# A change to a kernel

A Trainium2 kernel in raw Bass. Each change is traced through the code before it is run; then its result is given, and at the end why.

## The inputs

From the reference program:

~~~python
D_MODEL = 1024
BATCH = 1
SEQ = 256
DEPTH = 2
GRID_W = 64
CTX_LEN = 256
N_MIXERS = 2
EPS = 1e-6
MLA_HEADS = 16
Q_LORA = 512
KV_LORA = 256
QK_NOPE = 64
QK_ROPE = 32
V_HEAD = 64
ROPE_THETA = 10000.0
Q_BLOCK = 128
SSD_EXPAND = 2
SSD_INNER = SSD_EXPAND * D_MODEL
SSD_HEADDIM = 64
SSD_HEADS = SSD_INNER // SSD_HEADDIM
SSD_GROUPS = 4
SSD_STATE = 128
SSD_CONV = 5
SSD_CONV_DIM = SSD_INNER + 2 * SSD_GROUPS * SSD_STATE
SSD_IN_DIM = SSD_INNER + SSD_CONV_DIM + 2 * SSD_HEADS
CHUNK = 128
FFN_HIDDEN = ((8 * D_MODEL // 3 + 255) // 256) * 256
kernel_name = "hybrid_mla_ssd_diffusion_block"
_drawn_inputs = setup_inputs
def setup_inputs(seed: int = 0) -> dict:
    key = jax.random.key(seed)
    ks = jax.random.split(key, 32)
    NA = (DEPTH + 1) // 2
    NB = DEPTH // 2
    f32 = jnp.float32
    nrm = lambda k, shape, s: jax.random.normal(k, shape, f32) * s
    gain = lambda k, shape: 1.0 + 0.02 * jax.random.normal(k, shape, f32)
    dt0 = jnp.exp(jax.random.uniform(ks[22], (NB, 2, SSD_HEADS), f32, math.log(1e-3), math.log(1e-1)))
    return {
        "x": nrm(ks[0], (BATCH, SEQ, D_MODEL), 1.0),
        "c": nrm(ks[1], (BATCH, D_MODEL), 1.0),
        "ctx": nrm(ks[2], (BATCH, CTX_LEN, D_MODEL), 1.0),
        "c_ctx": nrm(ks[3], (D_MODEL,), 1.0),
        "ada_w": nrm(ks[4], (DEPTH, D_MODEL, 6 * D_MODEL), D_MODEL ** -0.5),
        "ada_b": nrm(ks[5], (DEPTH, 6 * D_MODEL), 0.02),
        "norm_mix": gain(ks[6], (DEPTH, D_MODEL)),
        "norm_ffn": gain(ks[7], (DEPTH, D_MODEL)),
        "ffn_w1": nrm(ks[8], (DEPTH, D_MODEL, FFN_HIDDEN), D_MODEL ** -0.5),
        "ffn_w3": nrm(ks[9], (DEPTH, D_MODEL, FFN_HIDDEN), D_MODEL ** -0.5),
        "ffn_w2": nrm(ks[10], (DEPTH, FFN_HIDDEN, D_MODEL), FFN_HIDDEN ** -0.5),
        "mla_w_in": nrm(ks[11], (NA, D_MODEL, Q_LORA + KV_LORA + QK_ROPE), D_MODEL ** -0.5),
        "mla_q_norm": gain(ks[12], (NA, Q_LORA)),
        "mla_w_uq": nrm(ks[13], (NA, Q_LORA, MLA_HEADS * (QK_NOPE + QK_ROPE)), Q_LORA ** -0.5),
        "mla_kv_norm": gain(ks[14], (NA, KV_LORA)),
        "mla_w_ukv": nrm(ks[15], (NA, KV_LORA, MLA_HEADS * (QK_NOPE + V_HEAD)), KV_LORA ** -0.5),
        "mla_w_o": nrm(ks[16], (NA, MLA_HEADS * V_HEAD, D_MODEL), (MLA_HEADS * V_HEAD) ** -0.5),
        "ssd_w_in": nrm(ks[17], (NB, D_MODEL, SSD_IN_DIM), D_MODEL ** -0.5),
        "ssd_conv_w": nrm(ks[18], (NB, SSD_CONV, SSD_CONV_DIM), SSD_CONV ** -0.5),
        "ssd_conv_b": nrm(ks[19], (NB, SSD_CONV_DIM), 0.02),
        "ssd_dt_bias": dt0 + jnp.log(-jnp.expm1(-dt0)),
        "ssd_a_log": jnp.log(jax.random.uniform(ks[20], (NB, 2, SSD_HEADS), f32, 1.0, 16.0)),
        "ssd_d": gain(ks[21], (NB, SSD_HEADS)),
        "ssd_norm": gain(ks[23], (NB, SSD_INNER)),
        "ssd_w_o": nrm(ks[24], (NB, SSD_INNER, D_MODEL), SSD_INNER ** -0.5),
        "final_norm": gain(ks[25], (D_MODEL,)),
    }
def setup_inputs(seed=0):
    import zlib
    import numpy as np
    out = dict(_drawn_inputs(seed))
    spreads = {}
    factors = {'norm_mix': 4.543,
     'norm_ffn': 2.882,
     'mla_q_norm': 8.0,
     'mla_kv_norm': 8.0,
     'ssd_conv_b': 25.156,
     'ssd_d': 64.0,
     'ssd_norm': 36.174,
     'final_norm': 8.308}
    for name, (base, spread) in spreads.items():
        noise = np.random.default_rng([zlib.crc32(name.encode()), seed]).standard_normal(out[name].shape)
        drawn = base * np.exp(spread * noise) if base else spread * noise
        out[name] = __import__('jax').numpy.asarray(drawn.astype(out[name].dtype))
    for name, factor in factors.items():
        out[name] = (out[name] * factor).astype(out[name].dtype)
    return out
~~~

## The kernel

This version passes the check below. Parts that the changes do not touch are left out, as marked.

~~~python
import numpy as np
D = 1024
CTX = 256
LAT = 256
TOK = CTX + LAT
KD = D // 128
HEADS = 16
ROPE = 32
QKD = 96
KQ = 512 // 128
KKV = 256 // 128
HID = 2816
KH = HID // 128
SH = 32
GH = 8
GROUPS = 4
GW = GH * 64
INNER = 2048
KI = INNER // 128
EPS = 1e-6
GRID_W = 64
PAR = {}
_at = 0
for _name, _n in (("c", 8), ("cctx", 8), ("ada_b", 96), ("norm_mix", 16), ("norm_ffn", 16), ("q_norm", 4),
                  ("kv_norm", 2), ("conv_w", 120), ("conv_b", 24), ("ssd_norm", 16), ("final", 8)):
    PAR[_name] = _at
    _at += _n
NPAR = _at
TAB = {"ident": 0, "gt": 128, "lt": 256, "le": 384, "ge": 512, "swap": 640, "cos": 768, "sin": 1024}
NTAB = 1280
IN = 0
VB = IN + KD
HP = VB + 2
WO = HP + 16
F0 = WO + 8
G0 = F0 + 2 * KH
BC = G0 + 3 * KD
DT = BC + 8
XS = DT + 1
ZS = XS + 16
SO = ZS + 16
F1 = SO + 2 * KD
G1 = F1 + 2 * KH
NBLK = G1 + 3 * KD
ADA0 = 16
# ... lines 46 to 52 stand in the diff
X_BANK = (5, 6, 7, 0)
PT_BANK = (5, 6, 2)
def g0(m):
    return G0 + 3 * m
def block_cols():
    cols = [1024] * NBLK
    for n in range(IN, IN + KD):
        cols[n] = 896
    for n in range(HP, HP + 16):
        cols[n] = 512
    cols[DT] = 512
    return cols
COLS = block_cols()
# ... lines 66 to 72 stand in the diff
SPLIT = {3: (5, 6, 7), 4: (7,)}
NB = [sum(k for v, k in enumerate(NORM_K[:w]) if v not in SPLIT and v != 2) for w in range(len(NORM_K) + 1)]
DONE = [len([v for v in range(w) if v not in SPLIT]) for w in range(len(NORM_K) + 1)]
def pooled(w):
    return NORM_K[w] - len(SPLIT[w]) if w in SPLIT else NORM_K[w] - 1
USED = [len([v for v in range(w) if v not in (0, 5) and v not in SPLIT]) for w in range(len(NORM_K) + 1)]
SQ = [sum(pooled(v) if v in SPLIT else NORM_K[v] for v in range(w) if v not in (0, 5)) for w in range(len(NORM_K) + 1)]
SHARED = (0, 6)
ACC = [6, 6, 6, 6, 3, 6, 6, 6]
ODD = [sum(NORM_K[v] // 2 for v in range(w) if v in SHARED) for w in range(len(NORM_K) + 1)]
NORM_BANK = [6, 7, 6, 6, 6, 6, 6, 6]
SQ_AT = {(3, 5): 2, (3, 6): 3, (3, 7): 4, (4, 7): 2}
HALF = ((1, 0, CTX), (0, CTX, TOK))
ADD1, ADD2, ADD3, ADD4 = 11, 20, 28, 36
def z_bank(t):
    return 4 + t % 2 if t < 4 else 5
SO_ORDER = [(m, 0) for m in range(4)] + [(m, 1) for m in range(4)] + [(m, r) for m in range(4, 8) for r in range(2)]
C_BANK = (6, 7, 0, 1)
def conv_bank(t):
    return X_BANK[t % 4] if t >= 8 else C_BANK[t - 4] if t >= 4 else (0, 1, 4, 5)[t]
def conv_block(t):
    return BC + t if t < 8 else XS + t - 8
def conv_splits(t):
    first = ([BC + 4, BC + 5], [BC + 6, BC + 7], [DT], [XS], [XS + 1], [XS + 2], [XS + 3], [])
    return first[t] if t < 8 else [XS + t - 4]
SO_BANK = (0, 1, 2, 3, 5, 7, 4, 0)
STATE_TILES = (((0, 0), (1, 2), (2, 4)), ((0, 1), (1, 3), (3, 5)))
def late(t, k):
    return t >= k if isinstance(t, int) else True
def program(nc, a, out):
    import concourse.bass as bass
    from concourse import mybir
    from contextlib import ExitStack
    f32, f32r = mybir.dt.float32, mybir.dt.float32r
    ALU, ACT, AX = mybir.AluOpType, mybir.ActivationFunctionType, mybir.AxisListType
    MUL, ADD, SUB = ALU.mult, ALU.add, ALU.subtract
    ds = bass.ds
    with ExitStack() as fixed:
        def sb(name, shape, dt=f32, stack=fixed):
            return stack.enter_context(nc.sbuf_tensor(name, shape, dt))
        def sem(name):
            return fixed.enter_context(nc.semaphore(name))
# ... lines 115 to 138 left out
            cgh, cgl = (sb(f"c_gained_{p}", [128, KKV, TOK], f32r, ph) for p in ("hi", "lo"))
        with ExitStack() as ph:
            Hmh, Hml = (sb(f"mla_h_{p}", [128, KD, TOK], f32r, ph) for p in ("hi", "lo"))
            Oh, Ol = Hmh, Hml
            cq = sb("cq", [128, KKV, TOK], f32, ph)
            vec_mla = sb("vec_weights", [128, 2, 1024], f32, ph)
            prod_mla = sb("vec_products", [128, 1024], f32, ph)
            kf = sb("k_heads", [128, 4, TOK], f32, ph)
            cnh, cnl = (sb(f"c_normed_{p}", [128, KQ + KKV, TOK], f32r, ph) for p in ("hi", "lo"))
# ... lines 148 to 159 left out
            H0h, H0l = (sb(f"ffn0_h_{p}", [128, KD, TOK], f32r, ph) for p in ("hi", "lo"))
            U0h, U0l = (sb(f"ffn0_hidden_{p}", [128, KH, TOK], f32r, ph) for p in ("hi", "lo"))
# ... lines 162 to 167 left out
                H1h, H1l = (sb(f"ssd_h_{p}", [128, KD, TOK], f32r, ph2) for p in ("hi", "lo"))
# ... lines 169 to 177 left out
                Hyh, Hyl = (sb(f"y_{p}", [128, KI, LAT], f32r, ph2) for p in ("hi", "lo"))
# ... lines 179 to 204 left out
            H2h, H2l = (sb(f"ffn1_h_{p}", [128, KD, LAT + 2], f32r, ph) for p in ("hi", "lo"))
            U1h, U1l = (sb(f"ffn1_hidden_{p}", [128, KH, LAT], f32r, ph) for p in ("hi", "lo"))
# ... lines 207 to 209 left out
        w_hi, w_lo, w_used = sem("w_hi"), sem("w_lo"), sem("w_used")
# ... lines 211 to 252 left out
        def _(sp):
            def load(n, s, dst_cols, src):
                if late(n, RING):
                    sp.wait_ge(w_lo, n - RING + 1)
                sp.dma_start(raw[s % RING][:, 0:dst_cols], src).then_inc(raw_loaded[s % RING], 16)
            def one(name, t):
                return a[name][ds(t, 1), :, :].rearrange("o p n -> (o p) n")
            def vec(v, dst):
                if late(v, 2):
                    sp.wait_ge(vec_used, v - 1)
                sp.dma_start(dst, one("vec_w", v)).then_inc(vec_in[v % 2], 16)
            def ada_start(q):
                sp.dma_start(astart[:, 2 * q:2 * q + 2, :], a["ada_w"][2 * q:2 * q + 2, :, :].rearrange("o p n -> p o n")).then_inc(ada_first[q], 16)
            sp.dma_start(par[:, :], a["par"]).then_inc(par_in, 16)
            for i in range(2):
                sp.dma_start(X[:, 4 * i:4 * i + 4, :], a["xT"][:, 4 * i:4 * i + 4, :]).then_inc(x_in[i], 16)
            ada_start(0)
            sp.dma_start(tab[:, :], a["tab"]).then_inc(inputs_in, 16)
            ada_start(1)
            ada_start(2)
            ada_start(3)
            load(IN, IN, 896, one("w_in", 0))
            load(IN + 1, IN + 1, 896, one("w_in", 1))
            ada_start(4)
            ada_start(5)
            load(IN + 2, IN + 2, 896, one("w_in", 2))
            load(IN + 3, IN + 3, 896, one("w_in", 3))
            ada_start(6)
            ada_start(7)
            load(IN + 4, IN + 4, 896, one("w_in", 4))
            sp.dma_start(crow[:, :, :], a["crow"]).then_inc(crow_in, 16)
            vec(0, vec_mla[:, 0, :])
            vec(1, vec_mla[:, 1, :])
            for t in range(5, 8):
                load(IN + t, IN + t, 896, one("w_in", t))
            sp.dma_start(rows[:, :], a["rows"]).then_inc(inputs_in, 16)
            for t in range(2):
                load(VB + t, VB + t, 1024, one("w_uv", t))
            for t in range(2):
                vec(2 + t, vec_mla[:, t, :])
            for b in range(4):
                load(HP + b, HP + b, 512, one("w_heads", b))
            vec(4, vec_mla[:, 0, :])
            load(HP + 4, HP + 4, 512, one("w_heads", 4))
            vec(5, vec_mla[:, 1, :])
            for b in range(5, 8):
                load(HP + b, HP + b, 512, one("w_heads", b))
            at = VEC_HEADS
            for i in range(HEADS):
                b = i + 8
                if b < 16:
                    load(HP + b, HP + b, 512, one("w_heads", b))
                elif i - 8 < 4:
                    t = i - 8
                    load(WO + t, WO + t, 1024, one("w_o", t))
# ... lines 308 to 317 stand in the diff
            def two(j):
                for r in range(2):
                    sp.wait_ge(vec_used, VEC_FFN + 2 * j + r - 1)
                    sp.dma_start(vec_w[r], one("vec_w", VEC_FFN + 2 * j + r)).then_inc(vec_in[r], 16)
            both(0, 0)
            both(1, 1)
            sp.wait_ge(h_lo, 16)
            for u in range(2):
                both(2 + u, u)
                two(u)
            with sp.Fori(2, KH // 2) as i:
                for u in range(2):
                    both(2 * i + u, u)
                    two(2 * i + u - 2)
            K3 = ((0, 8), (8, 16), (16, KH))
            for m in range(8):
                for r, (k0, k1) in enumerate(K3):
                    load(g0(m) + r, g0(m) + r, 128 * (k1 - k0), one("w2", m)[:, 128 * k0:128 * k1])
                    if 3 * m + r in (1, 3, 6, 9, 12, 15, 18, 21):
                        two(KH - 2 + (1, 3, 6, 9, 12, 15, 18, 21).index(3 * m + r))
            for t in range(8):
                load(BC + t, BC + t, 1024, one("w_xbc", t))
            load(DT, DT, 512, a["w_dt"])
            with sp.Fori(0, 4) as i:
                for u in range(4):
                    load(XS + 4 * i + u, XS + u, 1024, one("w_xbc", 8 + 4 * i + u))
            with sp.Fori(0, 4) as i:
                for u in range(4):
                    load(ZS + 4 * i + u, ZS + u, 1024, one("w_z", 4 * i + u))
            with sp.Fori(0, 4) as i:
                for u in range(4):
                    load(SO + 4 * i + u, SO + u, 1024, one("w_so", 4 * i + u))
            with sp.Fori(0, KH // 2) as i:
                for u in range(2):
                    load(F1 + 4 * i + 2 * u, F1 + 2 * u, 1024, one("w1", KH + 2 * i + u))
                    load(F1 + 4 * i + 2 * u + 1, F1 + 2 * u + 1, 1024, one("w3", KH + 2 * i + u))
            with sp.Fori(0, 2) as i:
                for u in range(4):
                    for r, (k0, k1) in enumerate(K3):
                        load(G1 + 12 * i + 3 * u + r, G1 + 3 * u + r, 128 * (k1 - k0), one("w2", 8 + 4 * i + u)[:, 128 * k0:128 * k1])
            for k in range(KD):
                sp.wait_ge(out_done, k + 1)
# ... lines 360 to 362 left out
        def _(pool):
# ... lines 364 to 462 left out
            pool.wait_ge(w_used, ZS)
# ... lines 464 to 487 left out
        def _(act):
            A = nc.scalar.activation
            def hi(n, s):
                if isinstance(n, int) and n >= NBLK:
                    return
                act.wait_ge(raw_loaded[s % RING], 4 * (n - s % RING) + 16)
                if late(n, RING):
                    act.wait_ge(w_used, n - RING + 1)
                c = COLS[s]
                A(wh[s % RING][:, 0:c], raw[s % RING][:, 0:c], ACT.Copy).then_inc(w_hi, 1)
            def square(w, k, src):
                m = SQ[w] + k
                if k >= 2:
                    act.wait_ge(sq_used, m - 1 - USED[w])
                else:
                    act.wait_ge(sum_done, DONE[w])
                A(T[:, m % 2, 0:src.shape[-1]], src, ACT.Square).then_inc(sq_ready, 1)
            def squares(w, m, q0, c0):
                act.wait_ge(added, q0 + m + 1)
                square(w, m, X[:, m, c0:TOK])
            def rms(w, n, dim):
                act.wait_ge(sum_done, DONE[w] + 1)
                if w >= 1:
                    act.wait_ge(inv, DONE[w])
                A(T[:, 4, 0:n], bank[NORM_BANK[w]][:, 0:n], ACT.Sqrt, bias=eps[:, 0:1], scale=1.0 / dim).then_inc(root, 1)
            def sqrt_table(i):
                A(spare[:, i:i + 1], eps[:, 0:1], ACT.Sqrt)
            def square_half(w, i, m, h, count):
                act.wait_ge(added, count)
                _, c0, c1 = HALF[h]
                A(T[:, SQ_AT[w, m], c0:c1], X[:, m, c0:c1], ACT.Square).then_inc(h_sq, 1)
            def rms_half(w, h):
                _, c0, c1 = HALF[h]
                act.wait_ge(h_sum, 2 * (w - 3) + h + 1)
                A(T[:, 4, c0:c1], bank[6 + h][:, 0:256], ACT.Sqrt, bias=eps[:, 0:1], scale=1.0 / D).then_inc(h_root, 1)
            def his_half(w, h, ks, hdst, gn, shift):
                m, c0, c1 = HALF[h]
                b = 2 * (w - 3) + h
                for k in ks:
                    if k % 2 == 0:
                        act.wait_ge(h_nv, 4 * b + k // 2 + 1)
                        A(hdst[:, k, c0:c1], T[:, 2 + k // 2 % 2, c0:c1], ACT.Identity, bias=shift(k, m)).then_inc(h_hi, 1)
                    else:
                        act.wait_ge(h_nx, 4 * b + k // 2 + 1)
                        v = T[:, 6 + k // 2 % 2, c0:c1]
                        A(v, v, ACT.Identity, bias=shift(k, m), scale=gn(k, m)).then_inc(h_odd, 1)
                        act.wait_ge(h_odd, 4 * b + k // 2 + 1)
                        A(hdst[:, k, c0:c1], v, ACT.Copy).then_inc(h_hi, 1)
            def norm_halves(w, n, base, hdst, gn, shift):
                S = len(SPLIT[w])
                for i, m in enumerate(SPLIT[w]):
                    square_half(w, i, m, 0, base + i + 1)
                hi(n, n)
# ... lines 541 to 554 stand in the diff
                t0 = groups[0][1]
                for k in ks or range(NORM_K[w]):
                    act.wait_ge(nv, NB[w] + k + 1)
                    for g, (m, c0, c1) in enumerate(groups):
                        v = T[:, 2 + k % 2, c0 - t0:c1 - t0]
                        if shift is None:
                            ins = A(hdst(k, c0, c1), v, ACT.Copy)
                        else:
                            ins = A(hdst(k, c0, c1), v, ACT.Identity, bias=shift(k, m))
                    ins.then_inc(nhi, 1)
            def his_shared(w, groups, hdst, gn, shift):
                t0, t1 = groups[0][1], groups[-1][2]
                for k in range(NORM_K[w]):
                    if k % 2 == 0:
                        act.wait_ge(nv, NB[w] + k + 2)
                        for m, c0, c1 in groups:
                            v = T[:, 2 + k // 2 % 2, c0 - t0:c1 - t0]
                            if shift is None:
                                ins = A(hdst(k, c0, c1), v, ACT.Copy)
                            else:
                                ins = A(hdst(k, c0, c1), v, ACT.Identity, bias=shift(k, m))
                    else:
                        act.wait_ge(nx, ODD[w] + k // 2 + 1)
                        for m, c0, c1 in groups:
                            v = T[:, 6 + k // 2 % 2, c0 - t0:c1 - t0]
                            if shift is None:
                                ins = A(v, v, ACT.Copy, scale=gn(k, m))
                            else:
                                ins = A(v, v, ACT.Identity, bias=shift(k, m), scale=gn(k, m))
                        ins.then_inc(nodd, 1)
                        act.wait_ge(nodd, ODD[w] + k // 2 + 1)
                        ins = A(hdst(k, t0, t1), T[:, 6 + k // 2 % 2, 0:t1 - t0], ACT.Copy)
                    ins.then_inc(nhi, 1)
            act.wait_ge(par_in, 16)
            act.wait_ge(ones_set, 1)
            A(scm[:, :, 0:2].rearrange("p k s -> p s k"), par[:, 0:16].rearrange("p (s k) -> p s k", s=2), ACT.Silu).then_inc(silu_c, 1)
            act.wait_ge(ones_set, 3)
            sqrt_table(0)
            for k in range(KD):
                if k % 4 == 0:
                    act.wait_ge(x_in[k // 4], 16)
                A(T[:, k, :], X[:, k, :], ACT.Square).then_inc(x_sq, 1)
            rms(0, TOK, D)
# ... lines 598 to 762 left out
            for m in range(5):
                hi(WO + m + RING, WO + m + RING)
# ... lines 765 to 788 left out
            def z_out(t):
                act.wait_ge(w_used, ZS + t + 1)
                A(zs[:, t, :], bank[z_bank(t)][:, 0:LAT], ACT.Copy).then_inc(z_cp, 1)
                hi(ZS + t + 4, ZS + t + 4)
# ... lines 793 to 921 left out
            for m in range(8):
# ... lines 923 to 932 left out
                else:
                    hi(SO + 2 * m - 8, SO + 2 * m - 8)
                    hi(SO + 2 * m - 7, SO + 2 * m - 7)
# ... lines 936 to 942 left out
            for n in range(8, 12):
                hi(SO + n, SO + n)
# ... lines 945 to 952 left out
            for m in range(1, 8):
                if m in (1, 2, 4, 5):
                    n = SO + 12 + (1, 2, 4, 5).index(m)
                    hi(n, n)
                if m == 6:
                    hi(SO + 16, SO + 16)
                    hi(SO + 17, SO + 17)
                if m == 7:
                    hi(SO + 18, SO + 18)
                gained_hi(m)
                squares(6, m, ADD2, CTX)
            hi(SO + 19, SO + 19)
# ... lines 965 to 983 left out
        def _(dve):
            V = nc.vector
            def lo(n, s):
                if isinstance(n, int) and n >= NBLK:
                    return
                dve.wait_ge(w_hi, n + 1)
                c = COLS[s]
                V.tensor_tensor(wl[s % RING][:, 0:c], raw[s % RING][:, 0:c], wh[s % RING][:, 0:c].bitcast(f32), SUB).then_inc(w_lo, 1)
# ... lines 992 to 994 left out
            def norm(w, src, nk, groups, gn, hdst, ldst, shift, between=lambda k: None):
# ... lines 996 to 1002 left out
                def value(k):
                    if k >= (4 if shared else 2):
                        dve.wait_ge(nlo, b + k - (3 if shared else 1))
                    for m, c0, c1 in groups:
                        ins = V.scalar_tensor_tensor(T[:, slot(k), c0 - t0:c1 - t0], src(k, c0, c1), gn(k, m),
                                                     T[:, 5, c0 - t0:c1 - t0], MUL, MUL)
                    ins.then_inc(nv, 2 if shared else 1)
                def low(k):
                    dve.wait_ge(nhi, b + k + 1)
                    if shared and k % 2:
                        V.tensor_tensor(ldst(k, t0, t1), T[:, 6 + k // 2 % 2, 0:t1 - t0], hdst(k, t0, t1).bitcast(f32), SUB).then_inc(nlo, 1)
                        return
                    for m, c0, c1 in groups:
                        v, h = T[:, slot(k), c0 - t0:c1 - t0], hdst(k, c0, c1).bitcast(f32)
                        if shift is None:
                            ins = V.tensor_tensor(ldst(k, c0, c1), v, h, SUB)
                        else:
                            ins = V.scalar_tensor_tensor(ldst(k, c0, c1), v, shift(k, m), h, ADD, SUB)
                    ins.then_inc(nlo, 1)
                if shared:
                    value(0)
                    for k in range(0, nk, 2):
                        if k + 2 < nk:
                            value(k + 2)
# ... lines 1027 to 1030 left out
                value(0)
                for k in range(1, nk):
                    between(k - 1)
                    value(k)
# ... lines 1035 to 1037 left out
            def ada_rows(g, used, acc):
                dve.wait_ge(ada_used, used)
# ... lines 1040 to 1042 left out
            def ada_out(g, layer, it):
                dve.wait_ge(row_tr, g + 1)
                V.tensor_tensor(mod[layer][:, ds(4 * it, 4), :], bank[7][:, 256:384].rearrange("p (m c) -> p m c", c=32)[:, :, 0:2],
                                par[:, ds(PAR["ada_b"] + 48 * layer + 4 * it, 4)].unsqueeze(2).to_broadcast([128, 4, 2]), ADD).then_inc(mod_ev, 1)
            def matvec(v, r, buf, prod, layer, t):
# ... lines 1048 to 1050 left out
                for s, (dst, done) in enumerate(((prod[:, :], vec_out), (buf, vec_used))):
                    m = mod[layer][:, ds(t, 1), s:s + 1].rearrange("p t s -> p (t s)")
                    V.scalar_tensor_tensor(dst, buf, 1.0, crow[:, s, :], MUL, MUL, accum_out=m).then_inc(done, 1)
            def matvec_mla(v):
                matvec(v, v % 2, vec_mla[:, v % 2, :], prod_mla, 0, ADA0 + v)
            def bias(layer, t0, t1, vectors):
                dve.wait_ge(vec_used, vectors)
                ab = par[:, PAR["ada_b"] + 48 * layer + t0:PAR["ada_b"] + 48 * layer + t1]
                V.tensor_tensor(mod[layer][:, t0:t1, :], mod[layer][:, t0:t1, :],
                                ab.unsqueeze(2).to_broadcast([128, t1 - t0, 2]), ADD).then_inc(vec_bias, 1)
            def gains(which, layer, chunk, name, ready, groups, k):
                dve.wait_ge(ready, groups)
                g = par[:, PAR[name] + 8 * layer:PAR[name] + 8 * layer + 8]
                V.scalar_tensor_tensor(gain[which][:, :, :], mod[layer][:, 8 * chunk:8 * chunk + 8, :], 1.0,
# ... lines 1065 to 1188 left out
            def head(i, v):
# ... lines 1190 to 1198 left out
                if i in ROPE_STEPS:
# ... lines 1200 to 1216 left out
            inverse(0, 1)
            inverse(0, 2)
            lo(HP + 7, HP + 7)
            for i in range(HEADS):
                head(i, VEC_HEADS + VEC_STEPS.index(i) if i in VEC_STEPS else None)
            out_low(15)
            bias(0, 16, 24, 8)
            dve.wait_ge(vec_bias, 1)
            def add(used, m, u, layer, chunk, groups):
                dve.wait_ge(w_used, used)
                for src, c0, c1 in groups:
                    x = X[:, ds(m, 1), c0:c1].rearrange("p o t -> p (o t)")
                    b0 = c0 - groups[0][1]
                    ins = V.scalar_tensor_tensor(x, bank[u][:, b0:b0 + c1 - c0],
                                                 mod[layer][:, ds(8 * chunk + m, 1), src], x, MUL, ADD)
                ins.then_inc(added, 1)
            def add_half(ready, count, m, o, h, layer, chunk):
                dve.wait_ge(ready, count)
                src, c0, c1 = HALF[h]
                V.scalar_tensor_tensor(X[:, m, c0:c1], o[:, 0:256], mod[layer][:, 8 * chunk + m, src:src + 1],
                                       X[:, m, c0:c1], MUL, ADD).then_inc(added, 1)
            def norm_halves(w, n, base, lat_outs, used, gn, hdst, ldst, shift):
                S = SPLIT[w]
                layer, chunk = 0, 2 if w == 3 else 5
                def inverse(h):
                    _, c0, c1 = HALF[h]
                    dve.wait_ge(h_root, 2 * (w - 3) + h + 1)
                    V.reciprocal(T[:, 5, c0:c1], T[:, 4, c0:c1]).then_inc(h_inv, 1)
                    dve.wait_ge(h_inv, 2 * (w - 3) + h + 1)
                def value(h, k):
                    m, c0, c1 = HALF[h]
                    if k >= 4:
                        dve.wait_ge(h_lo, 8 * (2 * (w - 3) + h) + k - 3)
                    V.scalar_tensor_tensor(T[:, 2 + k // 2 % 2, c0:c1], X[:, k, c0:c1], gn(k, m), T[:, 5, c0:c1], MUL, MUL).then_inc(h_nv, 1)
                def low(h, k):
                    m, c0, c1 = HALF[h]
                    dve.wait_ge(h_hi, 8 * (2 * (w - 3) + h) + k + 1)
                    hk = hdst[:, k, c0:c1].bitcast(f32)
                    if k % 2:
                        V.tensor_tensor(ldst[:, k, c0:c1], T[:, 6 + k // 2 % 2, c0:c1], hk, SUB).then_inc(h_lo, 1)
                    else:
                        V.scalar_tensor_tensor(ldst[:, k, c0:c1], T[:, 2 + k // 2 % 2, c0:c1], shift(k, m), hk, ADD, SUB).then_inc(h_lo, 1)
# ... lines 1259 to 1283 stand in the diff
                for k in range(0, KD, 2):
                    if k + 2 < KD:
                        value(1, k + 2)
                    low(1, k)
                    low(1, k + 1)
# ... lines 1289 to 1295 stand in the diff
            for i, m in enumerate(SPLIT[3]):
                add_half(half_out, i + 1, m, bank[1 + i], 0, 0, 2)
            norm_halves(3, F0 + 1, 5, (bank[4], bank[5], bank[0]), WO + 6, lambda k, m: gain[1][:, k, m:m + 1],
                        H0h, H0l, lambda k, m: mod[0][:, 24 + k, m:m + 1])
            def hidden(j, g, u, nt, Uh, Ul, n, s):
                lo(n + 4, s + 4)
                dve.wait_ge(w_used, n + 2)
                dve.wait_ge(silu_done, g + 1)
                if late(g, 2):
                    dve.wait_ge(hid_lo, g - 1)
                V.tensor_tensor(T[:, 2 + u, 0:nt], bank[3 + 2 * u][:, 0:nt], T[:, u, 0:nt], MUL).then_inc(hid_f, 1)
                lo(n + 5, s + 5)
                dve.wait_ge(hid_hi, g + 1)
                V.tensor_tensor(Ul[:, ds(j, 1), :].rearrange("p o t -> p (o t)"), T[:, 2 + u, 0:nt],
                                Uh[:, ds(j, 1), :].rearrange("p o t -> p (o t)").bitcast(f32), SUB).then_inc(hid_lo, 1)
            for j in range(4):
                hidden(j, j, j % 2, TOK, U0h, U0l, F0 + 2 * j, F0 + 2 * j)
                for r in range(2):
                    matvec(VEC_FFN + 2 * j + r, r, vec_w[r], vec_prod, 0, 40 + 2 * j + r)
            bias(0, 40, 48, VEC_FFN + 8)
            with dve.Fori(2, KH // 2) as i:
                for u in range(2):
                    j = 2 * i + u
                    hidden(j, j, u, TOK, U0h, U0l, F0 + 4 * i + 2 * u, F0 + 2 * u)
                    for r in range(2):
                        matvec(VEC_FFN + 2 * j + r, r, vec_w[r], vec_prod, 1, 2 * j + r - 8)
            for m in range(7):
                for n in range(g0(m), g0(m + 1)):
                    if n == g0(m) + 2:
                        if m == 0:
                            dve.wait_ge(vec_bias, 3)
                        add(g0(m) + 3, m, m % 2, 0, 5, both)
                    lo(n + RING, n + RING)
                if m < 6:
                    for r in range(2):
                        matvec(VEC_FFN + 2 * (KH + m) + r, r, vec_w[r], vec_prod, 1, 2 * (KH + m) + r - 8)
                if m == 5:
                    bias(1, 0, 48, VEC)
                    gains(2, 1, 1, "norm_mix", vec_bias, 4, 3)
                    gains(3, 1, 4, "norm_ffn", vec_bias, 4, 4)
            add_half(half_out, 4, 7, bank[1], 0, 0, 5)
            norm_halves(4, BC + 1, ADD1 + 7, (bank[2],), g0(7) + 1, lambda k, m: gain[2][:, k, m:m + 1],
                        H1h, H1l, lambda k, m: mod[1][:, k, m:m + 1])
# ... lines 1339 to 1404 left out
            def states(e):
                g, d_ = divmod(e, 2)
                dve.wait_ge(st_cp, e + 1)
                dve.wait_ge(st_mm, 3 * e + 3)
                dtot = et[:, 320 + 32 * d_ + GH * g:320 + 32 * d_ + GH * g + GH]
                if e >= 2:
                    dve.wait_ge(y_off, 2 * (e // 2))
                V.tensor_tensor(heads64(T[:, 6, :]), heads64(bank[0][:, :]), per_head(dtot), MUL).then_inc(st_dec, 1)
                dve.wait_ge(st_dec, e + 1)
                if e >= 2:
                    dve.wait_ge(off_mm, 2 * e - 2)
                V.tensor_tensor(hst[:, e % 2, 1, :], T[:, 6, :], bank[1][:, :], ADD).then_inc(st_sum, 1)
            def carried(e):
                g, d_ = divmod(e, 2)
                for z in range(2):
                    c = z if d_ == 0 else 1 - z
                    dve.wait_ge(off_mm, 2 * e + z + 1)
                    ec = per_head(et[:, 192 + 64 * c + 32 * d_ + GH * g:192 + 64 * c + 32 * d_ + GH * g + GH])
                    y, src = Y[:, 2 * (g % 2) + c, :], heads64(bank[2 + z][:, :])
                    if d_ == 0:
                        if g >= 2:
                            dve.wait_ge(yt_mm, 2 * g - 2)
                        V.tensor_tensor(heads64(y), src, ec, MUL).then_inc(off_rd, 1)
                    else:
                        dve.wait_ge(st_sum, e + 1)
                        if 2 * g + z >= 1:
                            dve.wait_ge(y_off, 2 * g + z)
                        V.tensor_tensor(heads64(T[:, 6, :]), src, ec, MUL).then_inc(off_rd, 1)
                        dve.wait_ge(off_rd, 2 * e + z + 1)
                        V.tensor_tensor(y, y, T[:, 6, :], ADD).then_inc(y_off, 1)
            def undecayed(m):
                g, c = divmod(m, 2)
                dve.wait_ge(gb, m + 1)
                dve.wait_ge(gf, m + 1)
                V.tensor_tensor(T[:, 2:4, :], T[:, 2:4, :], T[:, 4:6, :], ADD).then_inc(gd, 1)
            def decayed(m):
                dve.wait_ge(gd, m + 1)
                dve.wait_ge(dec_exp, 2 * m + 2)
                if m >= 2:
                    dve.wait_ge(dg_mm, m - 1)
                V.tensor_tensor(weights_at(m % 2), E[:, :, :], T[:, 2:4, :].rearrange("p a (h q) -> p (a h) q", q=128), MUL).then_inc(wf, 1)
            def add_diagonal(m):
                g, c = divmod(m, 2)
                y = Y[:, 2 * (g % 2) + c, :]
                dve.wait_ge(yx, m + 1)
                dve.wait_ge(dg_mm, m + 1)
                V.tensor_tensor(y, y, bank[4][:, :], ADD).then_inc(y_done, 1)
            def gate(m):
                g, c = divmod(m, 2)
                dve.wait_ge(yt_mm, m + 1)
                dve.wait_ge(z_done, g + 1)
                z = zs[:, 4 * g:4 * g + 4, 128 * c:128 * c + 128]
                V.tensor_tensor(z, bank[4][:, :].rearrange("p (f q) -> p f q", q=128), z, MUL).then_inc(yt_done, 1)
            def gated_los(g):
                for k in range(4 * g, 4 * g + 4):
                    dve.wait_ge(hy_hi, k + 1)
                    V.scalar_tensor_tensor(hyl(k), zs[:, k, :], par[:, PAR["ssd_norm"] + k:PAR["ssd_norm"] + k + 1],
                                           hyh(k).bitcast(f32), MUL, SUB).then_inc(hy_lo, 1)
            def scale_add(m):
                dve.wait_ge(w_used, SO + (5 + m if m < 4 else 2 * m + 2))
                V.tensor_tensor(T[:, 2 + m % 2, 0:LAT], bank[SO_BANK[m]][:, 0:LAT], T[:, 5, 0:LAT], MUL).then_inc(so_scaled, 1)
                dve.wait_ge(so_scaled, m + 1)
                V.scalar_tensor_tensor(X[:, m, CTX:TOK], T[:, 2 + m % 2, 0:LAT], mod[1][:, 16 + m, 0:1],
                                       X[:, m, CTX:TOK], MUL, ADD).then_inc(added, 1)
            states(0)
            lo(ZS + 4, ZS + 4)
            lo(ZS + 5, ZS + 5)
            undecayed(0)
            carried(0)
            decayed(0)
# ... lines 1475 to 1496 stand in the diff
                lo(SO + n, SO + n)
            inverse_root(5, LAT)
            dve.wait_ge(inv, DONE[5] + 1)
            xlat = [(0, CTX, TOK)]
            dve.wait_ge(h2_hi, 1)
            V.tensor_tensor(H2l[:, :, LAT:LAT + 2], mod[1][:, 24:32, :], H2h[:, :, LAT:LAT + 2].bitcast(f32), SUB).then_inc(h2_lo, 1)
            def gained_lo(m):
                dve.wait_ge(h2_hi, m + 2)
                V.scalar_tensor_tensor(H2l[:, m, 0:LAT], X[:, m, CTX:TOK], gain[3][:, m, 0:1], H2h[:, m, 0:LAT].bitcast(f32),
                                       MUL, SUB).then_inc(h2_lo, 1)
            for m in range(8):
                scale_add(m)
                if m:
                    gained_lo(m - 1)
                if m in (1, 2, 3, 4):
                    lo(SO + 11 + m, SO + 11 + m)
                if m == 5:
                    lo(SO + 16, SO + 16)
                    lo(SO + 17, SO + 17)
                if m == 6:
                    lo(SO + 18, SO + 18)
            gained_lo(7)
            lo(SO + 19, SO + 19)
            inverse_root(6, LAT)
            dve.wait_ge(inv, DONE[6] + 1)
            def hidden_low(j, u):
                dve.wait_ge(hid_hi, KH + j + 1)
                V.tensor_tensor(U1l[:, ds(j, 1), :].rearrange("p o t -> p (o t)"), T[:, 2 + u, 0:LAT],
                                U1h[:, ds(j, 1), :].rearrange("p o t -> p (o t)").bitcast(f32), SUB).then_inc(hid_lo, 1)
            def hidden_scaled(j, u, n, s):
                dve.wait_ge(w_used, n + 1)
                dve.wait_ge(silu_done, KH + j - 1)
                V.tensor_tensor(T[:, 6 + u, 0:LAT], bank[2 + 2 * u][:, 0:LAT], T[:, 5, 0:LAT], MUL).then_inc(f1_scaled, 1)
                V.tensor_copy(shift_out[:, u, 0:1], bank[2 + 2 * u][:, LAT:LAT + 1]).then_inc(f1_scaled, 1)
                if late(j, 1):
                    hidden_low(j - 1, 1 - u)
                lo(n + 4, s + 4)
                dve.wait_ge(w_used, n + 2)
                V.tensor_tensor(T[:, 2 + u, 0:LAT], bank[3 + 2 * u][:, 0:LAT], T[:, 5, 0:LAT], MUL).then_inc(f3_scaled, 1)
                V.tensor_copy(shift_out[:, u, 1:2], bank[3 + 2 * u][:, LAT:LAT + 1]).then_inc(f3_scaled, 1)
                lo(n + 5, s + 5)
                dve.wait_ge(f3_scaled, 2 * j + 2)
# ... lines 1539 to 1559 left out
        def _(pe):
# ... lines 1561 to 1598 left out
            def half_sum(w, h):
                _, c0, c1 = HALF[h]
                S = SPLIT[w]
                pe.wait_ge(sq_used, SQ[w] + pooled(w) - USED[w])
                mm(bank[6 + h][:, 0:256], ones[:, :], T[:, ACC[w], c0:c1], start=True, stop=False)
                for i, m in enumerate(S):
                    pe.wait_ge(h_sq, 6 * (w - 3) + len(S) * h + i + 1)
                    last = mm(bank[6 + h][:, 0:256], ones[:, :], T[:, SQ_AT[w, m], c0:c1], start=False, stop=i == len(S) - 1)
# ... lines 1607 to 1788 left out
            def head(i):
# ... lines 1790 to 1796 left out
                if i in ROPE_STEPS:
# ... lines 1798 to 1813 left out
                if i in ROPE_STEPS:
# ... lines 1815 to 1819 left out
            def wo_part(k0, k1):
                pe.wait_ge(q_nope, HEADS)
                pe.wait_ge(w_lo, WO + 1)
                pe.wait_ge(o_lo, 4 * k1)
                for k in range(k0, k1):
                    w = slice(128 * k, 128 * k + 128)
                    last = three(bank[7][:, :], wh[WO % RING][:, w], wl[WO % RING][:, w], Oh[:, k, :], Ol[:, k, :], k == 0, k == KD - 1)
# ... lines 1827 to 1844 left out
            for m in range(1, 5):
                if m >= 3:
                    pe.wait_ge(added, m - 1)
                tile(WO + m, WO + m, bank[m % 2][:, :], lambda k: Oh[:, k, :], lambda k: Ol[:, k, :], 0, 8, True, True).then_inc(w_used, 1)
            for h, banks in ((0, (1, 2, 3)), (1, (4, 5, 0))):
                _, c0, c1 = HALF[h]
                for m, b in zip(SPLIT[3], banks):
                    if b < 2:
                        pe.wait_ge(added, 5 - b)
                    tile(WO + m, WO + m, bank[b][:, 0:256], lambda k: Oh[:, k, c0:c1], lambda k: Ol[:, k, c0:c1],
# ... lines 1855 to 1964 left out
            def z_tile(t):
                if t >= 2:
                    pe.wait_ge(z_cp, t - 1 if t < 4 else t)
                tile(ZS + t, ZS + t, bank[z_bank(t)][:, 0:LAT], lambda k: H1h[:, k, CTX:TOK],
# ... lines 1969 to 1977 left out
            def states(e):
                g, d_ = divmod(e, 2)
                if e:
                    pe.wait_ge(st_sum, e)
                for s, (tt, _row) in enumerate(STATE_TILES[d_]):
                    i = 3 * e + s
                    pe.wait_ge(xs_f, i + 1)
                    mm(bank[s // 2][:, :], Bt[:, tt, g, :], xsf[i % 6], start=s != 1, stop=s != 0).then_inc(st_mm, 1)
            def carried(e):
                g, d_ = divmod(e, 2)
                for z in range(2):
                    c = z if d_ == 0 else 1 - z
                    pe.wait_ge((st_cp, st_sum)[z], e + 1)
                    if e:
                        pe.wait_ge(off_rd, 2 * e + z - 1)
                    cs = slice(128 * c, 128 * c + 128)
                    mm(bank[2 + z][:, :], CT[:, g, cs], hst[:, e % 2, z, :], start=True, stop=True).then_inc(off_mm, 1)
# ... lines 1995 to 2011 left out
            def out_part(n, m, w0, k0, nk, first, final):
                pe.wait_ge(w_lo, SO + n + 1)
                sl = (SO + n) % RING
# ... lines 2015 to 2030 left out
            states(0)
# ... lines 2032 to 2039 left out
            carried(0)
            states(1)
# ... lines 2042 to 2045 left out
            carried(1)
            for m in range(8):
                if m < 6:
                    states(m + 2)
# ... lines 2050 to 2058 left out
                if m < 6:
                    carried(m + 2)
# ... lines 2061 to 2123 left out
def lay_out(i):
# ... lines 2125 to 2154 left out
    o["w_o"] = tiles(i["mla_w_o"][0])
# ... lines 2156 to 2177 left out
~~~

## The check

Each version is built for the chip and then run in the instruction-level simulator with its race detector on. The run must end, and the outputs must be finite and agree with the reference within bounds. A version can fail by a data race, a semaphore race, a deadlock, NaN or inf, wrong values, a read of memory that it has not written, or a refusal by the build. The simulator fills memory that was never written with NaN and refuses most reads of bytes that still belong to an earlier tile.

## Change 1, to the kernel above

~~~diff
--- before.py
+++ after.py
@@ -46,7 +46,7 @@
 VEC = 80
 VEC_IN = 3
 VEC_HEADS = 6
-VEC_OUT = 18
+VEC_OUT = 14
 VEC_FFN = 24
 RING = 4
 CB_BANK = (1, 4)
@@ -66,7 +66,7 @@
 HEAD_BLOCKS = [("K", 0), ("C", 0), ("A", 0), ("B", 0)] + [(kind, g) for g in range(1, 4) for kind in "ACKB"]
 ROPE_STEPS = [b - 3 for b, (kind, g) in enumerate(HEAD_BLOCKS) if kind == "C" and g]
 WO_PART = {12: (0, 4), 13: (4, 6), 15: (6, 7)}
-VEC_STEPS = [i for i in range(15) if i not in ROPE_STEPS]
+VEC_STEPS = [0, 1, 4, 5, 7, 8, 11, 13]
 def q_slot(h):
     return h % 6
 NORM_K = [8, 2, 4, 8, 8, 0, 8, 8]
@@ -308,10 +308,13 @@
                 if i in VEC_STEPS:
                     vec(at, vec_mla[:, at % 2, :])
                     at += 1
-            for t in range(4, 8):
-                for v in ((VEC_OUT, VEC_OUT + 1), (VEC_OUT + 2, VEC_OUT + 3), (VEC_OUT + 4,), (VEC_OUT + 5,))[t - 4]:
-                    vec(v, vec_mla[:, v % 2, :])
+            for t in range(4, 6):
                 load(WO + t, WO + t, 1024, one("w_o", t))
+                vec(VEC_OUT + t - 4, vec_mla[:, t % 2, :])
+            for t in range(6, 8):
+                load(WO + t, WO + t, 1024, one("w_o", t))
+            for v in range(VEC_OUT + 2, VEC_FFN):
+                vec(v, vec_mla[:, v % 2, :])
             def both(j, u):
                 load(F0 + 2 * j, F0 + 2 * u, 1024, one("w1", j))
                 load(F0 + 2 * j + 1, F0 + 2 * u + 1, 1024, one("w3", j))
@@ -541,14 +544,14 @@
                 if S == 3:
                     square_half(w, 0, 5, 1, base + 4)
                 rms_half(w, 0)
-                his_half(w, 0, (0, 1), hdst, gn, shift)
+                hi(n + 1, n + 1)
+                his_half(w, 0, (0, 1, 2, 3), hdst, gn, shift)
                 if S == 3:
                     square_half(w, 1, 6, 1, base + 5)
-                hi(n + 1, n + 1)
-                his_half(w, 0, (2, 3), hdst, gn, shift)
+                his_half(w, 0, (4, 5), hdst, gn, shift)
+                hi(n + 2, n + 2)
+                his_half(w, 0, (6, 7), hdst, gn, shift)
                 square_half(w, S - 1, 7, 1, base + 2 * S)
-                hi(n + 2, n + 2)
-                his_half(w, 0, (4, 5, 6, 7), hdst, gn, shift)
                 rms_half(w, 1)
                 his_half(w, 1, range(KD), hdst, gn, shift)
             def his(w, groups, hdst, shift, ks=None):
@@ -1259,25 +1262,25 @@
                 if len(S) == 3:
                     add_half(w_used, used, 5, lat_outs[0], 1, layer, chunk)
                 dve.wait_ge(added, base + len(S))
+                lo(n, n)
                 inverse(0)
                 value(0, 0)
                 value(0, 2)
-                if len(S) == 3:
-                    add_half(w_used, used + 1, 6, lat_outs[1], 1, layer, chunk)
                 low(0, 0)
                 low(0, 1)
-                lo(n, n)
                 value(0, 4)
                 low(0, 2)
                 low(0, 3)
+                if len(S) == 3:
+                    add_half(w_used, used + 1, 6, lat_outs[1], 1, layer, chunk)
+                value(0, 6)
                 lo(n + 1, n + 1)
-                add_half(w_used, used + 2, 7, lat_outs[-1], 1, layer, chunk)
-                value(0, 6)
                 low(0, 4)
                 low(0, 5)
-                lo(n + 2, n + 2)
+                add_half(w_used, used + 2, 7, lat_outs[-1], 1, layer, chunk)
                 low(0, 6)
                 low(0, 7)
+                lo(n + 2, n + 2)
                 dve.wait_ge(added, base + 2 * len(S))
                 inverse(1)
                 value(1, 0)
@@ -1289,7 +1292,7 @@
             for m in range(5):
                 add(WO + m + 1, m, m % 2 if m else 7, 0, 2, both)
                 lo(WO + m + RING, WO + m + RING)
-                for v in ((VEC_OUT, VEC_OUT + 1), (VEC_OUT + 2, VEC_OUT + 3), (VEC_OUT + 4,), (VEC_OUT + 5,), ())[m]:
+                for v in range(VEC_OUT + 2 * m, VEC_OUT + 2 * m + 2):
                     matvec_mla(v)
             bias(0, 24, 40, 24)
             gains(1, 0, 4, "norm_ffn", vec_bias, 2, 2)
@@ -1475,22 +1478,27 @@
             states(1)
             undecayed(1)
             carried(1)
-            for m in range(8):
-                if m < 7:
-                    decayed(m + 1)
-                if m < 6:
-                    states(m + 2)
-                    lo(ZS + 6 + 2 * m, ZS + 6 + 2 * m)
-                    undecayed(m + 2)
-                else:
-                    lo(ZS + 6 + 2 * m, ZS + 6 + 2 * m)
+            for m in range(6):
+                decayed(m + 1)
+                states(m + 2)
+                lo(ZS + 6 + 2 * m, ZS + 6 + 2 * m)
+                undecayed(m + 2)
                 add_diagonal(m)
                 lo(ZS + 7 + 2 * m, ZS + 7 + 2 * m)
-                if m in (2, 4, 6):
+                if m in (2, 4):
                     gated_los(m // 2 - 1)
                 gate(m)
-                if m < 6:
-                    carried(m + 2)
+                carried(m + 2)
+            decayed(7)
+            add_diagonal(6)
+            lo(SO + 2, SO + 2)
+            gate(6)
+            lo(SO + 3, SO + 3)
+            add_diagonal(7)
+            gated_los(2)
+            gate(7)
+            lo(SO + 4, SO + 4)
+            lo(SO + 5, SO + 5)
             lo(SO + 6, SO + 6)
             gated_los(3)
             for n in range(7, 12):
~~~

### Trace

1. The diff, hunk by hunk.
 - VEC_OUT goes from 18 to 14. VEC_STEPS becomes eight steps.
 - SP: vec 14 and 15 interleave with WO+4 and WO+5, then WO+6 and WO+7 load, then vec 16..23 (vec_mla, vec_in, vec_used).
 - ACT `norm_halves`: hi(n+1) and hi(n+2) move among the `his_half` parts, and later squares move (T slots 2, 3 and 4, wh ring).
 - DVE `norm_halves`: lo(n), add 6, add 7, value(0,6), lo(n+1) and lo(n+2) move.
 - DVE output loop: two matvecs for each m in 0..4.
 - DVE SSD tail: m=6 and m=7 are unrolled, with SO+2..SO+5 and gated_los(2) moved (bank 4, wl, hy_lo).

2. Vector numbering. HEAD_BLOCKS puts C1, C2, C3 at indices 5, 9, 13, so ROPE_STEPS = [2, 6, 10]. The old list had 15−3 = 12 steps and 6+12 = 18. The new one has 8 and 6+8 = 14, none of them a rope step. In `head(i, ...)`, v = 6+index gives 6..13, and SP's `at` runs the same 6..13. The output loop takes 14+2m and 15+2m, so m=4 ends at 23. All 24 vectors are covered once and in order.

3. Parity of the moved load: `vec(VEC_OUT + t - 4, vec_mla[:, t % 2, :])`. At t=4, v=14 is slot 0; at t=5, v=15 is slot 1. DVE reads `vec_mla[:, v % 2, :]`, the same slots.

4. Can SP and DVE block each other? `vec` waits `vec_used >= v-1`.
 - vec 14 wants 13 and vec 15 wants 14; the heads have consumed 0..13, so both go.
 - DVE m=0: lo(WO+4) needs that block, loaded before vec 14. Then come matvecs 14 and 15.
 - WO+7 waits w_lo ≥ WO+4, reached before the m=0 lo. vec 16 wants 15, met during m=0, and vec 17 wants 16.
 - m=1 uses 16 and 17; m=2 uses 18 and 19; m=3 uses 20 and 21.
 - m=4 runs lo(WO+8) = lo(F0) before its matvecs, and that block's load now follows vec 23, which wants vec_used 22. Matvec 21 ends m=3 and makes 22. The F0 load then issues, and matvecs 22 and 23 come after the lo. No cycle.

5. Readers of the results. `bias(0,16,24,8)` needs vectors 0..7, used within the heads. `bias(0,24,40,24)` waits all 24. The last reads of vec_mla finish before this bias, and H0 writes wait h_nv or h_nx, which follow it. vec_mla's space is reused by `U0h`, which ACT writes after those H0 waits, so that reuse is ordered.

6. `norm_halves(3)`: n=F0+1, base=5, used=WO+6. DVE has added=8 and then issues add 5 (added 9). lo(F0+1) waits w_hi F0+2. ACT's hi(F0+1) follows three squares at added 6, 7, 8 and waits w_used WO+6, the WO+5 latent tile. Neither needs inverse(0). ACT then squares block 5 at added 9, already issued ahead of lo. rms_half(0) gives h_root 1. No cycle.

7. ACT's hi(F0+2) now precedes his 0. It needs w_used WO+7, whose tile into bank 5 has no printed DVE dependence, and raw F0+2, whose load needs w_lo F0−1, long reached. The his parts 0..3 need h_nv 2 and Pool's h_nx 2; DVE has issued value 0 and 2. Lows 0..3 then run, with value 4 waiting h_lo 1. Add 6 gives added 10, and ACT's square of 6 waits `base + 5` = 10. Value 6 waits h_lo 3, which low(0,2) supplies. lo(F0+2) is met, then his 4 and 5 and lows 4 and 5.

8. Then ACT's hi(F0+3) waits w_used F0, the WO+7 tile, whose printed wait is added ≥ 5; raw F0+3 needs w_lo F0, from m=4. his 6 and 7 need h_nv 4, already issued. DVE issues add 7 (added 11), lows 6 and 7, and lo(F0+3). ACT's square of 7 waits `base + 2*S` = 11. h_sq order stays 5, 6, 7, so half_sum(3,1) counts 4, 5, 6 correctly.

9. Do squares overwrite live T bytes? Latent squares use columns 256:512 of slots 2, 3, 4; half-0 values use 0:256 of slots 2 and 3. The column ranges are disjoint. Half-1 values follow inverse(1), hence the sum that read the squares.

10. `norm_halves(4)`: n=BC+1, base=18. added=19 arrives; lo(BC+1) needs hi(BC+1) after one square, with w_used BC−2. hi(BC+2) wants BC−1 and hi(BC+3) wants BC, the w2 blocks of m=7. DVE's add 7 wants BC too. The last square waits 20, issued before low(0,6). The half-1 sum wants h_sq 8 = 6+2. Counts agree. PE's exact order here is left out.

11. Add 6 used to precede low(0,0) and now follows low(0,3). Could PE overwrite bank 5 on an h_lo wait alone? Add 6 still precedes h_lo 5 and add 7 precedes h_lo 7. A consumer completing a whole k loop for F0 before reaching bank 5 is covered; one interleaving tiles by k is not. PE's FFN opening is unprinted, so this stays a residual risk.

12. SSD tail. ZS+16=SO, so old m=6 gave SO+2 and SO+3 and m=7 gave SO+4 and SO+5. The new tail has each once, still ascending, so w_lo names the right blocks. Chunks 6 and 7 keep add_diagonal then gate, and gated_los(0), (1), (2), (3) stay ascending. The loop `range(6)` keeps states(2..7) and carried(2..7).

13. Does gate(6), waiting yt_mm 7, need a lo now behind it? lo(SO+3) moved after it. ACT at m=6 does hi(SO+4) and hi(SO+5), needing w_used SO+1 and SO+2 and loads at w_lo SO+1 and SO+2, all served by blocks SO and SO+1 from m=5. At m=7, hi(SO+6) and hi(SO+7) need lo(SO+2) and lo(SO+3), both ahead of add_diagonal(7). That matches PE using blocks 0 and 1 around chunk 6 and 2 and 3 around chunk 7. SO+4 carries (0,1), groups 2 and 3; were its group-2 part ahead of yt(7), gate(7) would stall before lo(SO+4). The PE lines that decide this are left out.

14. gated_los(2) reads `zs[:, k, :]` for k 8..11, while gates 6 and 7 write k 12..15: disjoint. It waits hy_hi 12, fed by gates 4 and 5. Running it after add_diagonal(7) hangs only if PE wants hy_lo 12 before diagonal 7; this too is unprinted.

15. Weighing. Every printed wait is met, the slots agree, and no new operand form appears. The riskiest new order is gate(6) and gate(7) ahead of lo(SO+3) and lo(SO+4), where a hang would show; ACT's `hi(SO + 2 * m - 8, ...)` schedule supports the order without closing it. The riskiest moved access, the add-6 read of bank 5, keeps `wait_ge(w_used, used + 1)`, which orders it after its producer. The forecast is a pass, with deadlock as the main alternative.

Verdict before the run: it passes the check (chance of passing: 74 in 100).

### Result

The version passed the check. It also gave the right result on a Trainium2 chip.

## Why change 1 passed

A near version deadlocked:

~~~text
DeadlockException: Deadlock detected!
simulate(): machine quiescent with 6 timeline(s) still parked — deadlock:
  Core 0: ACT waits for SP, SP waits for DVE, DVE waits for ACT.
  The program has branches, so an instruction said to be still to come may never run.
  Core 0: ACT is stuck at I-1756 (EventSemaphore, just before kernel.py:497): raw_loaded0 (Sem100) is 128 and must be >= 144. SP I-167 (DMACopy, kernel.py:257) would add 16, but comes 1 instruction after I-165, where SP is stuck; 18 more instructions would add to it.
[cut]
~~~

From that version to this one:

~~~diff
--- before.py
+++ after.py
@@ -67,5 +67,5 @@
 ROPE_STEPS = [b - 3 for b, (kind, g) in enumerate(HEAD_BLOCKS) if kind == "C" and g]
 WO_PART = {12: (0, 4), 13: (4, 6), 15: (6, 7)}
-VEC_STEPS = [i for i in range(15) if i not in ROPE_STEPS and i not in (3, 7, 11, 13)]
+VEC_STEPS = [0, 1, 4, 5, 7, 8, 11, 13]
 def q_slot(h):
     return h % 6
@@ -309,8 +309,11 @@
                     vec(at, vec_mla[:, at % 2, :])
                     at += 1
-            for t in range(4, 8):
-                for v in range(VEC_OUT + (0, 2, 4, 7)[t - 4], VEC_OUT + (2, 4, 7, 10)[t - 4]):
-                    vec(v, vec_mla[:, v % 2, :])
+            for t in range(4, 6):
                 load(WO + t, WO + t, 1024, one("w_o", t))
+                vec(VEC_OUT + t - 4, vec_mla[:, t % 2, :])
+            for t in range(6, 8):
+                load(WO + t, WO + t, 1024, one("w_o", t))
+            for v in range(VEC_OUT + 2, VEC_FFN):
+                vec(v, vec_mla[:, v % 2, :])
             def both(j, u):
                 load(F0 + 2 * j, F0 + 2 * u, 1024, one("w1", j))
~~~

The change was easiest to break in the order of SP's w_o loads and vectors, since the DVE loop runs `lo(WO + m + RING, WO + m + RING)` before its two matvecs.

In the near version, with `VEC_OUT` at 14, t=6 issued vectors 18, 19 and 20 before `load(WO + 6, ...)`. By `sp.wait_ge(vec_used, v - 1)`, vector 20 needs `vec_used` 19, the increment of matvec 18. That matvec belongs to m=2 and stands behind lo(WO+6). So SP waited for DVE, DVE for `w_hi` from ACT, and ACT for the load still behind SP's wait.

The message gives the same three-engine cycle. WO is 26, so WO+6 is block 32, slot 0, and hi waits for 4·32+16 = 144 on `raw_loaded0`, the printed value. The message does not name the stuck SP wait, but the code leaves only vector 20's: the waits of vectors 18 and 19 are met by matvecs 16 and 17 at m=1.

Here `for t in range(6, 8):` loads WO+6 and WO+7 with only vectors 14 and 15 ahead. Vector 15 needs `vec_used` 14, already supplied by the heads. The next load, F0, stands behind vector 23, which needs `vec_used` 22. Matvec 21 supplies it at the end of m=3, before lo(F0) at m=4.

The rule comes from the code: a load must not stand behind a wait that only work after its own lo can meet.

The trace in hindsight. The forecast was right. Step 4 decided it: it followed vectors 14 to 23 and the WO+4 to F0 loads against the matvecs, which is the place where the near version hung.

Step 8 is false in "`w_lo` F0, from m=4": count F0 is completed by lo(WO+7), which the loop issues at m=3. The conclusion stands.

Steps 10, 11, 13 and 14 rested partly on PE order that is left out. The pass settles that no hang or race arises there in the simulator, including gate(6) before lo(SO+3), gate(7) before lo(SO+4), and the later read of bank 5. The correct chip run agrees for that run. Step 13's link of SO+4 to groups 2 and 3 follows from `SO_ORDER` and the block width of eight k tiles; what stayed open was only the PE order around it.

To carry over. When vector loads and weight loads share one in-order issue stream and their counts per step change, compute for each weight load the highest `vec_used` value waited for ahead of it. Check that the matvec giving that value comes before the consumer's lo of that same block.
